# A change to a kernel

A Trainium2 kernel in Tile. Each change is traced through the code before it is run; then its result is given, and at the end why.

## The inputs

From the reference program:

~~~python
D_MODEL = 1024
BATCH = 1
SEQ = 512
DEPTH = 1
HEAD_DIM = 64
D_MIX = D_MODEL
A_HEADS = D_MIX // 2 // HEAD_DIM
A_KV = A_HEADS // 4
B_HEADS = D_MIX // 2 // HEAD_DIM
B_KV = B_HEADS // 4
D_A = A_HEADS * HEAD_DIM
D_B = B_HEADS * HEAD_DIM
KV_A = A_KV * HEAD_DIM
KV_B = B_KV * HEAD_DIM
N_HEADS_TOTAL = A_HEADS + B_HEADS
SWA_WINDOW = 128
ATTN_BLOCK = 128
CMP_LEN = 32
CMP_STRIDE = 16
CMP_HIDDEN = 256
SEL_LEN = 64
SEL_TOPK = 16
NSA_WINDOW = 512
NSA_Q_CHUNK = 32
N_NSA_BRANCHES = 3
N_BUCKETS = 32
MAX_DISTANCE = 128
FORCE_BONUS = 1e4
EPS = 1e-6
PROJ_SIZES = (D_A, KV_A, KV_A, D_A,
              D_B, KV_B, KV_B, KV_B, KV_B, KV_B, KV_B, D_B, B_HEADS * N_NSA_BRANCHES)
D_PROJ = sum(PROJ_SIZES)
kernel_name = "hybrid_swa_sink_nsa_adaln_block"
_drawn_inputs = setup_inputs
def setup_inputs(seed: int = 0) -> dict:
    key = jax.random.key(seed)
    ks = jax.random.split(key, 24)
    nrm = lambda k, shape, s: jax.random.normal(k, shape, jnp.float32) * s
    gain = lambda k, shape: 1.0 + 0.1 * jax.random.normal(k, shape, jnp.float32)
    L = DEPTH
    return {
        "x": nrm(ks[0], (BATCH, SEQ, D_MODEL), 1.0),
        "c": nrm(ks[1], (BATCH, D_MODEL), 1.0),
        "w_ada": nrm(ks[2], (L, D_MODEL, 3 * D_MODEL), 0.5 * D_MODEL ** -0.5),
        "b_ada": nrm(ks[3], (L, 3 * D_MODEL), 0.01),
        "norm_gain": gain(ks[4], (L, D_MODEL)),
        "w_in": nrm(ks[5], (L, D_MODEL, D_PROJ), D_MODEL ** -0.5),
        "b_nsa_gate": nrm(ks[6], (L, B_HEADS * N_NSA_BRANCHES), 0.1),
        "q_gain_a": gain(ks[7], (L, HEAD_DIM)),
        "k_gain_a": gain(ks[8], (L, HEAD_DIM)),
        "sinks": nrm(ks[9], (L, A_HEADS), 1.0),
        "q_gain_b": gain(ks[10], (L, HEAD_DIM)),
        "k_gain_cmp": gain(ks[11], (L, HEAD_DIM)),
        "k_gain_sel": gain(ks[12], (L, HEAD_DIM)),
        "k_gain_win": gain(ks[13], (L, HEAD_DIM)),
        "cmp_pos_k": nrm(ks[14], (L, CMP_LEN, HEAD_DIM), 0.5),
        "cmp_pos_v": nrm(ks[15], (L, CMP_LEN, HEAD_DIM), 0.5),
        "w_cmp_k1": nrm(ks[16], (L, CMP_LEN * HEAD_DIM, CMP_HIDDEN), (CMP_LEN * HEAD_DIM) ** -0.5),
        "w_cmp_k2": nrm(ks[17], (L, CMP_HIDDEN, HEAD_DIM), CMP_HIDDEN ** -0.5),
        "w_cmp_v1": nrm(ks[18], (L, CMP_LEN * HEAD_DIM, CMP_HIDDEN), (CMP_LEN * HEAD_DIM) ** -0.5),
        "w_cmp_v2": nrm(ks[19], (L, CMP_HIDDEN, HEAD_DIM), CMP_HIDDEN ** -0.5),
        "w_out": nrm(ks[20], (L, D_MIX, D_MODEL), D_MIX ** -0.5),
        "rel_bias": nrm(ks[21], (N_BUCKETS, N_HEADS_TOTAL), 0.5),
    }
def setup_inputs(seed=0):
    import zlib
    import numpy as np
    out = dict(_drawn_inputs(seed))
    spreads = {}
    factors = {'b_ada': 8.0,
     'norm_gain': 5.675,
     'b_nsa_gate': 8.0,
     'q_gain_a': 8.0,
     'k_gain_a': 8.0,
     'sinks': 40.15,
     'q_gain_b': 8.0,
     'k_gain_cmp': 8.0,
     'k_gain_sel': 8.0,
     'k_gain_win': 8.0,
     'cmp_pos_k': 8.0,
     'cmp_pos_v': 2.705,
     'w_cmp_k1': 5.355,
     'w_cmp_k2': 5.53,
     'rel_bias': 3.987}
    for name, (base, spread) in spreads.items():
        noise = np.random.default_rng([zlib.crc32(name.encode()), seed]).standard_normal(out[name].shape)
        drawn = base * np.exp(spread * noise) if base else spread * noise
        out[name] = __import__('jax').numpy.asarray(drawn.astype(out[name].dtype))
    for name, factor in factors.items():
        out[name] = (out[name] * factor).astype(out[name].dtype)
    return out
~~~

## The kernel

This version passes the check below. Parts that the changes do not touch are left out, as marked.

~~~python
from contextlib import ExitStack, contextmanager
import numpy as np
import concourse.bass as bass
import concourse.tile as tile
from concourse import mybir
from concourse._compat import with_exitstack
F32 = mybir.dt.float32
F32R = mybir.dt.float32r
I32 = mybir.dt.int32
BF16 = mybir.dt.bfloat16
AF = mybir.ActivationFunctionType
OP = mybir.AluOpType
AX = mybir.AxisListType
PSUM = bass.MemoryType.PSUM
DRAM = bass.MemoryType.DRAM
S, D, HD, NB = 512, 1024, 64, 4
EPS = 1e-6
BIG = 1e30
MAGIC, NEWTON = 0x5F1FFFF9, (0.703952253, 2.38924456)
BUCKET_STARTS = [0, 1, 2, 3, 4, 5, 6, 7, 8, 9, 10, 11, 12, 13, 14, 15, 16, 19, 21, 24, 27, 31, 35, 40,
                 46, 52, 59, 67, 77, 87, 99, 113]
LINE = 640
GW = 280
AHEAD = 6
NT2 = 46
WAIT_L, WAIT_M = 4, (0, 4)
PER_A, PER_B = 3.6, (3.5, 1.6, 7)
NEAR = 256
ND = (9, (0, 0, 0, 0, 0, 1, 1, 0), 2)
NR = 4
LW = 4
PE_MODS = 2
TAIL = """
h111 h121 h211 h221 l111 ha0 l121 ha1 yf3 l211 hy3 s1t1 ly3 h1t1 u0 l221 u0 ya2 u0 ya3 ha2 u0 s1t2
ha3 l1t1 u1 e0 la0 h1t2 la1 la2 la3 p11 e1 s2t1 l1t2 h2t1 s2t2 p16 f11 h122 l2t1 h2t2 yb0 p21 l2t2
# ... lines 36 to 40 left out
def rev(ap):
    dims = [list(e) for e in ap.ap]
    step, n = dims[-1]
    dims[-1] = [-step, n]
    return bass.AP(tensor=ap.tensor, offset=ap.offset + step * (n - 1), ap=dims)
class Stream:
    def __init__(self, gen):
        self.gen, self.done, self.debt = gen, False, 0.0
    def adv(self, us):
        self.debt += us
        while not self.done and self.debt > 0:
            try:
                self.debt -= next(self.gen)
            except StopIteration:
                self.done = True
    def drain(self):
        self.adv(1e9)
@contextmanager
def in_order(tc, after=(), only=None):
    traced = tc.nc.cur_bb.bb.instructions
    n = len(traced)
    last = dict(after)
    yield last
    info = mybir.DependencyInfo(mybir.DependencyClass.NoSync, mybir.DependencyReason.DATA)
    for i in tc.nc.cur_bb.bb.instructions[n:]:
        if only and i.engine not in only:
            continue
        if i.engine in last:
            tc.add_manual_dep(i, last[i.engine].name, info, reason="in_order")
        last[i.engine] = i
@with_exitstack
def hybrid_layer_kernel(ctx, tc, A, out):
    nc = tc.nc
    PE, DVE, ACT, POOL, SP = nc.tensor, nc.vector, nc.scalar, nc.gpsimd, nc.sync
    dram = ctx.enter_context(tc.tile_pool(name="dram", bufs=1, space=DRAM))
    con = ctx.enter_context(tc.tile_pool(name="con", bufs=1))
    t2 = ctx.enter_context(tc.tile_pool(name="t2", bufs=NT2))
    rawp = ctx.enter_context(tc.tile_pool(name="rawp", bufs=5))
    pw = ctx.enter_context(tc.tile_pool(name="pw", bufs=4))
    pwo = ctx.enter_context(tc.tile_pool(name="pwo", bufs=8))
    ot = ctx.enter_context(tc.tile_pool(name="ot", bufs=4))
    sm = ctx.enter_context(tc.tile_pool(name="sm", bufs=2))
    def T2(dt, name):
        return t2.tile([128, S], dt, name=name, tag="t2")
    def rsqrt(v, n, name="n_y"):
        y = sm.tile([128, n], F32, name=name)
        t = sm.tile([128, n], F32, name="n_t")
        DVE.tensor_scalar(y.bitcast(I32), v.bitcast(I32), -0.5, float(MAGIC), op0=OP.mult, op1=OP.add)
        DVE.tensor_tensor(t, y, y, op=OP.mult)
        DVE.scalar_tensor_tensor(t, t, -0.375 * NEWTON[0], v, op0=OP.mult, op1=OP.mult)
        DVE.scalar_tensor_tensor(y, t, 0.375 * NEWTON[0] * NEWTON[1], y, op0=OP.add, op1=OP.mult)
        DVE.tensor_tensor(t, y, y, op=OP.mult)
        DVE.scalar_tensor_tensor(t, t, 64.0 / 9.0, v, op0=OP.mult, op1=OP.mult)
        DVE.scalar_tensor_tensor(t, t, -10.0 / 3.0, t, op0=OP.add, op1=OP.mult)
        DVE.scalar_tensor_tensor(y, t, 5.0, y, op0=OP.add, op1=OP.mult)
        return y
    cT = con.tile([128, 8], F32, name="cT")
    first = con.tile([128, 160], F32, name="first")
    prm, ident = first[:, 0:32], first[:, 32:160]
    rest = con.tile([128, 1223], F32, name="rest")
    sml, anti = rest[:, 0:416], rest[:, 416:544]
    pos = rest[:, 544:576].rearrange("p (a b) -> p a b", a=2)
    w2 = rest[:, 576:832].rearrange("p (a b d) -> p a b d", a=2, b=2)
    cmask = rest[:, 832:960].rearrange("p (a b) -> p a b", a=NB)
    own, tri, far, gains = rest[:, 960:962], rest[:, 962:1090], rest[:, 1090:1218], rest[:, 1218:1223]
    qgb, kgc = sml[:, 128:192], sml[:, 320:384]
    bnsa, sinks = sml[:, 384:408], sml[:, 408:416]
    ones = con.tile([128, 1], F32, name="ones")
    DVE.memset(ones, 1.0)
    ones_sq = con.tile([128, 128], F32, name="ones_sq")
    POOL.memset(ones_sq, 1.0)
    hh = [T2(F32R, f"hh{k}") for k in range(8)]
    hl = [T2(F32R, f"hl{k}") for k in range(8)]
    scrow = con.tile([128, D], F32, name="scrow")
    gate = con.tile([128, 8], F32, name="gate")
    line_d = dram.tile([2, 8, LINE], F32, name="line_d")
    kg = con.tile([128, HD], F32, name="kg")
    kgain = con.tile([128, 3], F32, name="kgain")
    nsink = con.tile([128, 8], F32, name="nsink")
    sc_col = con.tile([128, 8], F32, name="sc_col")
    prm1 = con.tile([128, 8], F32, name="prm1")
    prmg = con.tile([128, 16], F32, name="prmg")
    va = con.tile([128, NB, 128], F32, name="va")
    va_step = con.tile([128, NB - 1, 128], F32, name="va_step")
    vs = con.tile([128, NB, 128], F32, name="vs")
    vw = con.tile([128, NB, 128], F32, name="vw")
    gsig = con.tile([128, NB, 24], F32, name="gsig")
    grev = con.tile([128, NB, 24], F32, name="grev")
# ... lines 129 to 133 left out
    def load_next():
        if pending:
            g, h = pending.pop(0)
            t = rawp.tile([128, 4, GW], F32, name="raw")
            if g[:4] == "gate":
                raws[g, h] = t.rearrange("p a b -> p (a b)")[:, 0:D]
            elif g in OUT:
                raws[g, h] = t.rearrange("p a b -> p (a b)")[:, 0:D]
            else:
                raws[g, h] = t[:, :, 0:A["w_" + g].shape[3]]
            SP.dma_start(raws[g, h], A["w_" + g][h])
    COL = ("kv_cmp", "z_a0", "z_a1", "z_b0", "z_b1", "o0")
    OUT = ("o1", "o2", "o3")
# ... lines 147 to 150 left out
    def split(g, p):
        if g in COL:
            src = raws[g, p % 2][:, :, 128 * (p // 2):128 * (p // 2) + 128]
        else:
            src = raws[g, p // 2][:, 2 * (p % 2):2 * (p % 2) + 2, :]
        sh = [src.shape[1], src.shape[2]]
        view = lambda t: t[:, 0:sh[0] * sh[1]].rearrange("p (k n) -> p k n", k=sh[0])
        wh = view(pw.tile([128, 2 * GW], F32R, name="wh"))
        wl = view(pw.tile([128, 2 * GW], F32R, name="wl"))
        ACT.activation(wh, src, AF.Copy)
        DVE.tensor_tensor(wl, src, wh.bitcast(F32), op=OP.subtract)
        pieces[g, p] = (wh, wl)
        if p == 3 or (p == (2 if g in COL else 1)):
            load_next()
    def split_to(g, p, ahead):
        while split_done[0] < min(len(split_list), split_pos[g, p] + ahead + 1):
            n, q = split_list[split_done[0]]
            if not all((n, h) in raws for h in ((0, 1) if n in COL else (q // 2,))):
                break
            split(n, q)
            split_done[0] += 1
    st = ExitStack()
    stp = st.enter_context(tc.tile_pool(name="stp", bufs=1))
    ps_pj = ctx.enter_context(tc.tile_pool(name="ps_pj", bufs=2, space=PSUM))
    spb = st.enter_context(tc.tile_pool(name="spb", bufs=1, space=PSUM))
    xTp = stp.tile([128, 8, S], F32, name="xTp")
    xT = [xTp[:, k] for k in range(8)]
    ada, wst = {}, {}
    ada_ring = stp.tile([128, NR, 2 * D], F32, name="ada_ring")
    wst_ring = stp.tile([128, NR, 768], F32, name="wst_ring")
    def load_ada(k):
        t = ada_ring[:, k % NR]
        if k < PE_MODS:
            ada[k] = t.rearrange("p (a b c) -> p a b c", a=8, b=2)
            parts = t.rearrange("p (a b) -> p a b", a=4)
            n = k + 1
            for e in range(0, 4, n):
                SP.dma_start(parts[:, e:e + n], A["w_ada_cols"][k, e:e + n].rearrange("a p n -> p a n"))
        else:
            ada[k] = t.rearrange("p (a b) -> p a b", a=2)
            for e in range(2):
                SP.dma_start(ada[k][:, e], A["w_ada_rows"][k - PE_MODS][:, e])
    def load_wst(k):
        wst[k] = wst_ring[:, k % NR]
        SP.dma_start(wst[k], A["w_qkv_a"][k])
    scz = con.tile([128, 8, 32], F32, name="scz")
    macc = {}
    AB = con.tile([128, 8, 2], F32, name="AB")
    def mod_rows(k, es=(0, 1)):
        for e in es:
            factor, start = ((0.5, prm[:, k:k + 1]), (prmg[:, 8 + k:9 + k], prmg[:, k:k + 1]))[e]
            DVE.tensor_tensor_reduce(out=ada[k][:, e], in0=ada[k][:, e], in1=scrow, scale=factor, scalar=start,
                                     op0=OP.mult, op1=OP.add, accum_out=AB[:, k, 1 - e:2 - e])
    def mod_pe(k, between=lambda: None):
        pm = ps_pj.tile([128, 512], F32, name="pj")[:, 0:256]
        for j in range(8):
            c = j % 4
            if j == 4:
                between()
            PE.matmul(pm[32 * c:32 * c + 32, :], scz[:, j, :], ada[k][:, j].rearrange("p a b -> p (a b)"),
                      start=j < 4, stop=j >= 4, skip_group_check=True)
        macc[k] = stp.tile([128, 2, 128], F32, name="macc0", bufs=2)
        ACT.activation(macc[k].rearrange("p a b -> p (a b)"), pm, AF.Copy)
    pj_q = [spb.tile([128, 512], F32, name=f"sq{tb}") for tb in range(4)]
    pj_kv = [spb.tile([128, 2, 256], F32, name=f"skv{p}") for p in range(2)]
    line_raw = rawp.tile([128, 4, GW], F32, name="raw").rearrange("p a b -> p (a b)")
# ... lines 217 to 219 left out
    ws_ring = [[stp.tile([128, 768], F32R, name=f"sw{n}{e}") for e in "hl"] for n in range(3)]
    pcs = {}
    def mod_col(k):
        pc = pcs[k] = ps_pj.tile([128, 512], F32, name="pj")
        for s in range(2):
            PE.matmul(pc[:, s:s + 1], macc[k][:, s, :], ones, start=True, stop=True)
    def mod_ab(k):
        pc = pcs.pop(k)
        DVE.tensor_tensor(AB[:, k, 1:2], pc[:, 0:1], prm[:, k:k + 1], op=OP.add)
        DVE.scalar_tensor_tensor(AB[:, k, 0:1], pc[:, 1:2], prm1[:, k:k + 1], prm[:, 24 + k:25 + k],
                                 op0=OP.add, op1=OP.mult)
    def weights_high(k):
        ws[k] = ws_ring[k % 3]
        ACT.activation(ws[k][0], wst[k], AF.Copy)
    def weights_low(k):
        DVE.tensor_tensor(ws[k][1], wst[k], ws[k][0].bitcast(F32), op=OP.subtract)
    def scaled(k, by, parts=(slice(0, S),)):
        y[k] = xT[k]
        for c in parts:
            DVE.tensor_tensor(y[k][:, c], xT[k][:, c], by[:, c], op=OP.mult)
    def h_high(k, parts=(slice(0, S),)):
        hf[k] = T2(F32, "hf")
        for t in (hh[k], hf[k]):
            for c in parts:
                ACT.activation(t[:, c], y[k][:, c], AF.Identity, bias=AB[:, k, 1:2], scale=AB[:, k, 0:1])
    def h_low(k):
        DVE.tensor_tensor(hl[k], hf[k], hh[k].bitcast(F32), op=OP.subtract)
    def first_proj(k, n, tbs=range(NB)):
        h, w = ((hh[k], ws[k][0]), (hh[k], ws[k][1]), (hl[k], ws[k][0]))[n]
        f, l = k == 0 and n == 0, k == 7 and n == 2
        for tb in tbs:
            lt = h[:, tb * 128:(tb + 1) * 128]
            PE.matmul(pj_q[tb], lt, w[:, 0:512], start=f, stop=l, skip_group_check=True)
            PE.matmul(pj_kv[tb // 2][:, tb % 2, :], lt, w[:, 512:768], start=f and tb % 2 == 0, stop=l,
                      skip_group_check=True)
    with in_order(tc) as begun:
        zero = con.tile([128, 512], BF16, name="zero")
        DVE.memset(zero, 0.0)
        DVE.memset(ada_ring[:, 0, 0:1], 0.0)
        DVE.memset(wst_ring[:, 0, 0:1], 0.0)
        POOL.memset(lsb[0:8, 0:LINE - NEAR], BIG)
        ACT.dma_start(cT, A["cT"])
        ACT.dma_start(first, A["first"])
        for k in range(8):
            SP.dma_start(xT[k], A["xT"][k])
        for k in range(NR):
            load_ada(k)
            load_wst(k)
            if k == 0:
                SP.dma_start(bl, A["bias"])
        for a, b in ((0, 544), (544, 832), (832, 1223)):
            SP.dma_start(rest[:, a:b], A["rest"][:, a:b])
        DVE.memset(scz, 0.0)
        eps = con.tile([128, 1], F32, name="eps")
        root = con.tile([128, NB], F32, name="root")
        DVE.memset(eps, EPS)
        def fillers(n, over=None):
            for _ in range(n):
                l, m = (zero[:, 0:128], zero) if over is None else (over[:, 0:128], over[:, 128:256])
                PE.matmul(pj_kv[0].rearrange("p a b -> p (a b)")[:, 0:m.shape[1]], l, m, start=True, stop=True)
        fillers(ND[0])
        th = con.tile([128, 8], F32, name="th")
        ACT.activation(th, cT, AF.Tanh, scale=0.5)
        ACT.activation(root[:, 0:1], ones, AF.Sqrt)
        DVE.scalar_tensor_tensor(sc_col, th, 1.0, cT, op0=OP.add, op1=OP.mult)
        for e in range(2):
            diag = scrow[:, 512 * e:512 * e + 512].rearrange("p (j q) -> p j q", j=4)
            DVE.tensor_tensor(diag, ident[:, None, :].to_broadcast([128, 4, 128]),
                              sc_col[:, 4 * e:4 * e + 4][:, :, None].to_broadcast([128, 4, 128]), op=OP.mult)
            PE.matmul(pj_q[e], ones_sq, diag.rearrange("p j q -> p (j q)"), start=True, stop=True)
        DVE.tensor_scalar(scz[:, :, 0], sc_col, 0.5, None, op0=OP.mult)
        DVE.tensor_scalar(prm1, prm[:, 8:16], 1.0, None, op0=OP.add)
        DVE.tensor_tensor(prmg[:, 0:8], prm1, prm[:, 24:32], op=OP.mult)
        DVE.tensor_scalar(prmg[:, 8:16], prm[:, 24:32], 0.5, None, op0=OP.mult)
        halves = [slice(0, 256), slice(256, 512)]
        pr = ps_pj.tile([128, 512], F32, name="pj")
        pl = pj_q[3][0:40, 0:NEAR]
        def sums(acc, f, l, tbs=range(NB)):
            for tb in tbs:
                PE.matmul(pr[:, tb:tb + 1], acc[:, tb * 128:(tb + 1) * 128], ones, start=f and tb == 0,
                          stop=l and tb == NB - 1, skip_group_check=True)
        for k in range(8):
            sq = T2(F32, "sq")
            if k in (0, 3, 6):
                sacc = sq
            fillers(ND[1][k], xT[k])
            for n, c in enumerate(halves if k == 7 else [slice(0, S)]):
                ACT.activation(sq[:, c], xT[k][:, c], AF.Square)
                if k not in (0, 3, 6):
                    DVE.tensor_tensor(sacc[:, c], sacc[:, c], sq[:, c], op=OP.add)
                if k == 7:
                    sums(sacc, False, True, (2 * n, 2 * n + 1))
            if k in (2, 5):
                sums(sacc, k == 2, False)
        sx = con.tile([128, NB], F32, name="sx")
        ACT.activation(root, pr[:, 0:NB], AF.Sqrt, scale=1.0 / D, bias=eps)
        DVE.tensor_scalar(sx, pr[:, 0:NB], -0.5 / D, -0.5 * EPS, op0=OP.mult, op1=OP.add)
        rx, t = (con.tile([128, NB], F32, name=n) for n in ("rx", "rt"))
        DVE.reciprocal(rx, root)
        DVE.tensor_tensor(t, rx, rx, op=OP.mult)
        DVE.tensor_tensor(t, t, sx, op=OP.mult)
        DVE.scalar_tensor_tensor(rx, t, 1.5, rx, op0=OP.add, op1=OP.mult)
        for e in range(2):
            ACT.activation(scrow[:, 512 * e:512 * e + 512], pj_q[e], AF.Copy)
        mod_pe(0)
        rbp = ps_pj.tile([128, 512], F32, name="pj")
        for tb in range(NB):
            PE.transpose(rbp[:, tb * 128:(tb + 1) * 128], rx[:, tb:tb + 1].to_broadcast([128, 128]), ident)
        mod_col(0)
        PE.matmul(pl, bl[:, NEAR:NEAR + 40], bl[:, 0:NEAR], start=True, stop=True)
        fillers(ND[2])
        weights_high(0)
        scaled(0, rbp, halves[:1])
        mod_ab(0)
        scaled(0, rbp, halves[1:])
        hf[0] = T2(F32, "hf")
        for c in halves:
            ACT.activation(hh[0][:, c], y[0][:, c], AF.Identity, bias=AB[:, 0, 1:2], scale=AB[:, 0, 0:1])
        ACT.copy(lsb[0:40, LINE - NEAR:LINE], pl)
        ACT.activation(hf[0], y[0], AF.Identity, bias=AB[:, 0, 1:2], scale=AB[:, 0, 0:1])
        weights_low(0)
        scaled(1, rbp)
        h_low(0)
        scaled(2, rbp)
        def new_tile(k):
            if k == 4:
                ACT.activation(root[:, 0:1], ones, AF.Exp)
            h_high(k, halves if k < 4 else (slice(0, S),))
            if k < 7:
                mod_rows(k + 1)
            if k < 3:
                scaled(k + 2, rbp)
            h_low(k)
            if 4 <= k < 7:
                scaled(k + 1, rbp)
            if k < 7:
                weights_high(k + 1)
                weights_low(k + 1)
        for k in range(8):
# ... lines 359 to 361 left out
            elif k == LW:
                for _ in range(5):
                    load_next()
            first_proj(k, 0)
            if k == 0:
                first_proj(0, 1, (0, 1))
                mod_pe(1)
                weights_high(1)
                weights_low(1)
                first_proj(0, 1, (2, 3))
                mod_col(1)
                mod_ab(1)
            else:
                first_proj(k, 1)
            if k < 7:
                new_tile(k + 1)
            if k == 0:
                ACT.copy(lsb[0:8, LINE - NEAR - 128:LINE - NEAR], lsb[0:8, LINE - NEAR:LINE - NEAR + 128])
                ACT.copy(lsb[32:40, 0:LINE - NEAR], lsb[32:40, LINE - NEAR:LINE - NEAR + 1].to_broadcast([8, LINE - NEAR]))
                for a in range(2):
                    SP.dma_start(line_d[a], lsb[32 * a:32 * a + 8, :])
# ... lines 383 to 385 left out
        DVE.scalar_tensor_tensor(kgain[:, 0:1], gains[:, 0:1], -(HD ** -0.5), gains[:, 2:3], op0=OP.mult, op1=OP.mult)
        DVE.scalar_tensor_tensor(kgain[:, 1:3], gains[:, 1:2].to_broadcast([128, 2]), -(HD ** -0.5), gains[:, 3:5],
                                 op0=OP.mult, op1=OP.mult)
        DVE.scalar_tensor_tensor(kg, qgb, HD ** -0.5, kgc, op0=OP.mult, op1=OP.mult)
        DVE.tensor_scalar(nsink, sinks, -1.0, None, op0=OP.mult)
    mp = ctx.enter_context(tc.tile_pool(name="mp", bufs=1))
    def W2(name, shape=(128, 512)):
        return mp.tile(list(shape), F32, name=name, tag="w2", bufs=5)
    qraw = mp.tile([128, NB, 512], F32, name="qraw")
    qsq = [T2(F32, f"qsq{tb}") for tb in range(NB)]
    kraw = T2(F32, "kraw").rearrange("p (t n) -> p t n", t=NB)
    ksq = W2("ksq").rearrange("p (t n) -> p t n", t=NB)
    for tb in range(NB):
        ACT.activation(qsq[tb], pj_q[tb], AF.Square)
    for p in range(2):
        ACT.activation(ksq[:, 2 * p:2 * p + 2], pj_kv[p][:, :, 0:128], AF.Square)
    for p in range(2):
        ACT.activation(kraw[:, 2 * p:2 * p + 2], pj_kv[p][:, :, 0:128], AF.Copy)
    for tb in range(NB):
        ACT.activation(qraw[:, tb], pj_q[tb], AF.Copy)
    for p in range(2):
        ACT.activation(va[:, 2 * p:2 * p + 2, :], pj_kv[p][:, :, 128:256], AF.Copy)
    st.close()
    ps_px = ctx.enter_context(tc.tile_pool(name="ps_px", bufs=1, space=PSUM))
    ps_t = ctx.enter_context(tc.tile_pool(name="ps_t", bufs=2, space=PSUM))
    ps_s = ctx.enter_context(tc.tile_pool(name="ps_s", bufs=2, space=PSUM))
    ps_o = ctx.enter_context(tc.tile_pool(name="ps_o", bufs=1, space=PSUM))
    def PT():
        return ps_t.tile([128, 512], F32, name="pt")
    n_pj = [0]
    def PJ():
        n_pj[0] += 1
        return (ps_px if n_pj[0] % 3 == 0 else ps_pj).tile([128, 512], F32, name="pj")
    def unit_nat(g, tbs, n, bank):
        cost = 3 * max(n, 256) * 0.000425
        for t, tb in enumerate(tbs):
            for k in range(8):
                split_to(g, k // 2, AHEAD)
                wh, wl = pieces[g, k // 2]
                for m, (h, w) in enumerate(((hh[k], wh), (hh[k], wl), (hl[k], wh))):
                    PE.matmul(bank[:, t * n:(t + 1) * n], h[:, tb * 128:(tb + 1) * 128], w[:, k % 2, :],
                              start=k == 0 and m == 0, stop=k == 7 and m == 2)
                yield cost
    def unit_col(g, ch, bank, src=(hh, hl), ahead=AHEAD):
        for k in range(8):
            split_to(g, 2 * ch + k // 4, ahead)
            wh, wl = (x[:, k % 4, :] for x in pieces[g, 2 * ch + k // 4])
            for m, (w, h) in enumerate(((wh, src[0][k]), (wh, src[1][k]), (wl, src[0][k]))):
                PE.matmul(bank, w, h, start=k == 0 and m == 0, stop=k == 7 and m == 2)
            yield 0.65
    chain = {}
    @contextmanager
    def block():
        with in_order(tc, chain, (PE.engine,)) as last:
            yield
        chain.update(last)
    HALF = (slice(0, 64), slice(64, 128))
# ... lines 443 to 445 left out
    for g in range(2):
        kT[0, g] = mp.tile([128, 2, S], F32R, name=f"kT0{g}")
        kTb[g] = mp.tile([128, 2, 2, S], F32R, name=f"kTb{g}")
        for br in range(2):
            kT[1 + br, g] = kTb[g][:, br]
    def sumsq(dst, src, nblk, on_act):
        sq = W2("sq")[:, 0:nblk * HD]
        if on_act:
            ACT.activation(sq.rearrange("p (a b) -> p a b", a=src.shape[1]) if len(src.shape) == 3 else sq,
                           src, AF.Square)
        else:
            POOL.tensor_tensor(sq, src, src, op=OP.mult)
        DVE.tensor_reduce(dst, sq.rearrange("p (b d) -> p b d", d=HD), AX.X, OP.add)
    def rnorm(ssq, n, name="n_y"):
        DVE.tensor_scalar(ssq, ssq, 1.0 / HD, EPS, op0=OP.mult, op1=OP.add)
        return rsqrt(ssq, n, name)
    def q_scale(src, rn, heads):
        qn = W2("qn", (128, 8, HD))
        DVE.tensor_tensor(qn.rearrange("p (t h) d -> p t h d", t=NB), src,
                          rn[:, :, :, None].to_broadcast([128, NB, 2, HD]), op=OP.mult)
        yield 0.0
        pt = PT()
        for tb in range(NB):
            PE.transpose(pt[:, tb * 128:(tb + 1) * 128], qn[:, 2 * tb:2 * tb + 2].rearrange("p a d -> p (a d)"), ident)
        blocks = lambda ap: ap.rearrange("p (t q) -> p t q", t=NB)
        for n, h in enumerate(heads):
            qs[h] = T2(F32R, f"qs{h}")
            high, low, part = blocks(qs[h][HALF[n], :]), blocks(qs[h][HALF[1 - n], :]), rev(blocks(pt[HALF[n], :]))
            ACT.activation(high, part, AF.Copy)
            DVE.tensor_tensor(low, part, high.bitcast(F32), op=OP.subtract)
        yield 0.44
    def k_scale(ty, src, rn):
        kn = W2("kn", (128, 8, HD))
        DVE.tensor_tensor(kn, src.rearrange("p t (g d) -> p (t g) d", d=HD), rn[:, :, None].to_broadcast([128, 8, HD]),
                          op=OP.mult)
        yield 0.0
        pt = PT()
        for t in range(NB):
            PE.transpose(pt[:, t * 128:(t + 1) * 128], kn[:, 2 * t:2 * t + 2].rearrange("p g d -> p (g d)"), ident)
        for g in range(2):
            part, k, w = pt[HALF[g], :], kT[ty, g], kgain[HALF[g], ty:ty + 1]
            for e in (g, 1 - g):
                ACT.activation(k[HALF[e], 0, :], part, AF.Copy, scale=w)
            for e in (g, 1 - g):
                DVE.scalar_tensor_tensor(k[HALF[e], 1, :], part, w, k[HALF[g], 0, :].bitcast(F32), op0=OP.mult,
# ... lines 491 to 493 left out
    def prep_a():
        ss = sm.tile([128, 40], F32, name="ss_a")
        for tb in range(NB):
            DVE.tensor_reduce(ss[:, 8 * tb:8 * tb + 8], qsq[tb].rearrange("p (b d) -> p b d", d=HD), AX.X, OP.add)
        DVE.tensor_reduce(ss[:, 32:40], ksq.rearrange("p t (g d) -> p (t g) d", d=HD), AX.X, OP.add)
        rn = rn_a[0] = rnorm(ss, 40, "n_a")
        yield 0.0
        yield from k_scale(0, kraw, rn[:, 32:40])
        yield from prep_q_a(0)
    def prep_q_a(r):
        pair = lambda ap: ap.rearrange("p (t g r) -> p t g r", t=NB, g=2)[:, :, :, r]
        q4 = qraw.rearrange("p t (g r d) -> p t g r d", g=2, r=4)
        yield from q_scale(q4[:, :, :, r], pair(rn_a[0][:, 0:32]), (r, 4 + r))
    X, vc, PTc = {}, {}, {}
    def cmp_x(kv, bank):
        tt = T2(F32, "cmpt").rearrange("p (g n i) -> p g n i", g=2, i=8)
        for g in range(2):
            for par in range(2):
# ... lines 512 to 515 left out
                else:
                    ACT.activation(dst, src, AF.Copy)
        x = mp.tile([128, 2, 2, 32, 8], F32, name="pp", bufs=3)
        with in_order(tc, begun):
# ... lines 520 to 524 left out
    def cmp_mlp():
        ph = ps_s.tile([128, 512], F32, name="s")
# ... lines 527 to 554 left out
        po = ps_s.tile([128, 512], F32, name="s")
        for hc in range(2):
            PE.matmul(po[0:64, 0:64], sT[:, hc, :], w2[:, 0, hc, :], start=hc == 0, stop=hc == 1)
        pv = ps_s.tile([128, 512], F32, name="s")
        for hc in range(2):
            PE.matmul(pv[:, 0:64], sTv[:, hc].rearrange("p a n -> p (a n)"), w2[:, 1, hc, :], start=hc == 0, stop=hc == 1)
        vd = mp.tile([128, 2, HD], F32, name="vd")
        DVE.tensor_tensor(vd, pv[:, None, 0:64].to_broadcast([128, 2, HD]),
                          own[:, :, None].to_broadcast([128, 2, HD]), op=OP.mult)
        for e in range(2):
            vc[e] = mp.tile([128, 2, HD], F32R, name=f"vc{e}")
        ACT.activation(vc[0], vd, AF.Copy)
        DVE.tensor_tensor(vc[1], vd, vc[0].bitcast(F32), op=OP.subtract)
        kcn = mp.tile([64, 2, HD], F32, name="kcn")
        sq = mp.tile([64, HD], F32, name="kcsq")
        ssk = sm.tile([128, 1], F32, name="ssk")
# ... lines 571 to 578 left out
        kTc = mp.tile([128, 2, 2, 32], F32R, name="kTc")
# ... lines 580 to 584 left out
    def cmp_attn():
        kTc = X["kTc"]
        L = [mp.tile([128, 2, 257], F32, name="pa", bufs=3).rearrange("p a b -> p (a b)")[:, 0:512]
             .rearrange("p (i h n) -> p i h n", i=2, n=32) for _ in range(2)]
        for i in range(NB):
            ps = ps_s.tile([128, 512], F32, name="s")
# ... lines 591 to 601 left out
        for e in range(2):
            Lv = L[e].rearrange("p i h n -> p (i h) n")
            m = sm.tile([128, 16], F32, name="cm")
# ... lines 605 to 608 left out
            dn = sm.tile([128, 16], F32, name="cd")
# ... lines 610 to 632 left out
    def gate_slice(q):
        for h in range(2):
            n, w = 2 * q + h, raws[f"gate{q}", h]
            DVE.tensor_tensor_reduce(out=w, in0=w, in1=scrow, scale=0.5, scalar=prm[:, 16 + n:17 + n],
                                     op0=OP.mult, op1=OP.add, accum_out=gate[:, n:n + 1])
            load_next()
            yield 0.0
    posts = []
    def with_posts(gen):
        for cost in gen:
            if posts:
                c = next(posts[0], None)
                if c is None:
                    posts.pop(0)
                else:
                    cost += c
            yield cost
    def flush_posts():
        while posts:
            yield from posts.pop(0)
    def post_k(ty, kr):
        ss = sm.tile([128, 8], F32, name="ss_k")
        sumsq(ss, kr.rearrange("p t n -> p (t n)"), 8, True)
        rn = rnorm(ss, 8)
        yield from k_scale(ty, kr, rn)
    def post_gate():
        gs = gsig.rearrange("p a b -> p (a b)")
        ACT.activation(gs, gs, AF.Tanh, scale=0.5)
        DVE.tensor_scalar(gs, gs, 0.5, 0.5, op0=OP.mult, op1=OP.add)
        pt = PT()
        PE.matmul(pt[:, 0:96], anti, gs, start=True, stop=True)
        DVE.tensor_copy(grev.rearrange("p a b -> p (a b)"), pt[:, 0:96])
        yield 0.2
    def post_q(qr, half):
        ss = sm.tile([128, 16], F32, name="ss_q")
        for p in range(2):
            sumsq(ss[:, 8 * p:8 * p + 8], qr[:, 2 * p:2 * p + 2].rearrange("p t n -> p (t n)"), 8, True)
        yield 0.0
        rn = rnorm(ss, 16).rearrange("p (t h) -> p t h", t=NB)
        for j in range(2):
            r = 2 * half + j
            yield from q_scale(qr[:, :, 128 * j:128 * j + 128].rearrange("p t (g d) -> p t g d", g=2),
                               rn[:, :, 2 * j:2 * j + 2], (8 + r, 12 + r))
    def cmp_side(kr):
        mlp = cmp_mlp()
        yield next(mlp)
        for _ in range(4):
            yield 0.0
        yield from post_k(1, kr)
        yield from mlp
    def gen1():
        for kv in range(2):
            b = PJ() if kv else ps_o.tile([128, 512], F32, name="po")
# ... lines 686 to 696 left out
        for tb in range(NB):
# ... lines 698 to 704 left out
        for half in range(2):
            qr = mp.tile([128, NB, 256], F32, name="pp", bufs=3)
# ... lines 707 to 716 left out
        ACT.activation(t, b, AF.Tanh, scale=0.5)
        z = W2("sza") if n < 4 else T2(F32, "szb")
        DVE.scalar_tensor_tensor(z, t, 1.0, b, op0=OP.add, op1=OP.mult)
# ... lines 720 to 730 left out
    TOK = (slice(0, 256), slice(256, 512))
    splits = {}
    def high(key, src, h, l):
        splits[key] = src, h, l
        ACT.activation(h, src, AF.Copy)
    def low(key):
        src, h, l = splits[key]
        DVE.tensor_tensor(l, src, h.bitcast(F32), op=OP.subtract)
    def y_full(c, o, z):
        yf[c] = T2(F32, "yf")
        DVE.scalar_tensor_tensor(yf[c], o, 0.5, z, op0=OP.mult, op1=OP.mult)
    def y_high(c):
        yh[c], yl[c] = T2(F32R, f"yh{c}"), T2(F32R, f"yl{c}")
        high(("y", c), yf[c], yh[c], yl[c])
        if c >= 4:
            r = c - 4
            for n, d, e in (("11", r, 0), ("12", c, 0), ("22", c, 1)):
                yp[n, r] = [x[d][:, TOK[e]] for x in (yh, yl)]
    def make_y(c, o, z):
        y_full(c, o, z)
        y_high(c)
        low(("y", c))
    def y_sums(r, second):
        (a0, a1), (b0, b1) = ([yf[c][:, t] for t in TOK] for c in (r, 4 + r))
        if not second:
            s12 = sums_y[r, 0] = T2(F32, "s12")
            DVE.tensor_tensor(s12[:, TOK[0]], a1, b1, op=OP.add)
            DVE.tensor_tensor(s12[:, TOK[1]], s12[:, TOK[0]], a0, op=OP.subtract)
        else:
            s34 = sums_y[r, 1] = T2(F32, "s34")
            DVE.tensor_tensor(s34[:, TOK[1]], b0, sums_y[r, 0][:, TOK[1]], op=OP.subtract)
            DVE.tensor_tensor(s34[:, TOK[0]], a0, a1, op=OP.subtract)
    def sums_high(r, second):
        t = [T2(F32R, n) for n in ("ysh", "ysl")]
        high(("s", r, second), sums_y[r, second], *t)
        for n, e in zip((("s1", "s2"), ("s3", "s4"))[second], TOK):
            yp[n, r] = [x[:, e] for x in t]
    sums_w = {}
    def w_block(g, p):
        if p[0] == "t":
            return sums_w[g, p]
        return raws[g, int(p[0]) - 1][:, 512 * int(p[1]) - 512:512 * int(p[1])]
    def w_sum(g, p):
        sums_w[g, p] = ot.tile([128, 512], F32, name="ot")
        a, b = {"t1": ("12", "11"), "t2": ("22", "t1"), "t3": ("22", "12"), "t4": ("21", "t2")}[p]
        DVE.tensor_tensor(sums_w[g, p], w_block(g, a), w_block(g, b), op=OP.subtract)
    def w_high(g, p):
        t = [pwo.tile([128, 512], F32R, name=n) for n in ("woh", "wol")]
        high((g, p), w_block(g, p), *t)
        pieces[g, p] = [x.rearrange("p (k n) -> p k n", k=4) for x in t]
    def gen2():
        posts.append(cmp_attn())
        for n in range(8):
            b = PJ()
            yield from with_posts(unit_col(f"z_{'ab'[n // 4]}{n % 4 // 2}", n % 2, b))
            posts.insert(0, post_z(n, b))
            if n in (1, 3):
                posts.append(gate_slice(2 + n // 2))
        yield from flush_posts()
    bias = {}
    def load_bias_a(r):
        t = mp.tile([128, 2, 256], F32, name="bias", bufs=4)
        src = line_d[0, r:r + 1, :]
        SP.dma_start(t, bass.AP(tensor=src.tensor, offset=src.offset + 256, ap=[[1, 128], [4 * LINE, 2], [1, 256]]))
        bias["a", r] = t
    def load_bias_b(r):
        for g in range(2):
            t = mp.tile([128, 512], F32, name="bias", bufs=4)
            src = line_d[1, 4 * g + r:4 * g + r + 1, :]
            SP.dma_start(t, bass.AP(tensor=src.tensor, offset=src.offset, ap=[[1, 128], [1, 512]]))
            bias["b", r, g] = t
    def slot_scores_both(sl, P):
        r = sl["id"][1]
        nm = sm.tile([128, 2, 2], F32, name="nm2", bufs=2)
        dn = sm.tile([128, 2, 2], F32, name="dn2", bufs=2)
        for g in range(2):
            ps = ps_s.tile([128, 512], F32, name="s")[:, 0:256].rearrange("p (b k) -> p b k", b=2)
# ... lines 808 to 817 left out
    def slot_scores(sl):
# ... lines 819 to 821 left out
        P = mp.tile([128, 2, 257], F32, name="pa", bufs=3) if kind == "a" else mp.tile([128, 2, 512], F32, name="pp", bufs=3)
# ... lines 823 to 825 left out
        nm = sm.tile([128, 2], F32, name="nm", bufs=4)
        dn = sm.tile([128, 2], F32, name="dn", bufs=4)
        if kind == "a":
            scores_a(r, i, lo, P, nm)
            P = P[:, :, 0:129]
        else:
            for g in range(2):
                ps = ps_s.tile([128, 512], F32, name="s")[:, 0:w]
# ... lines 834 to 838 left out
            P = P[:, :, 0:w]
# ... lines 840 to 842 left out
    def scores_a(r, i, lo, P, nm):
        ps = ps_s.tile([128, 512], F32, name="s").rearrange("p (g e k) -> p g e k", g=2, e=2)
# ... lines 845 to 857 left out
    def slot_scale(sl):
# ... lines 859 to 861 left out
        if br == 3:
            rr = sm.tile([128, 2, 2], F32, name="rr2", bufs=2)
# ... lines 864 to 869 left out
        rr = sm.tile([128, 2], F32, name="rr", bufs=4)
# ... lines 871 to 879 left out
    def slot_trans(sl):
# ... lines 881 to 883 left out
        if nb <= 2:
            T = T2(F32, "ptT").rearrange("p (g b q) -> p g b q", g=2, b=2)
# ... lines 886 to 895 left out
        else:
            sl["T"] = []
            for g in range(2):
                T = T2(F32, "ptT").rearrange("p (b q) -> p b q", b=4)
# ... lines 900 to 905 left out
    def slot_pv(sl):
        kind, r, br, i = sl["id"]
        if (kind, r) not in po:
            po[kind, r] = ps_o.tile([128, 512], F32, name="po")
# ... lines 910 to 981 left out
    def gen12():
        yield from gen1()
        yield from gen2()
# ... lines 985 to 992 left out
    fins = {}
    while ("o3", 0) not in raws:
        load_next()
    for g in (1, 2, 3):
        for ch in range(2):
            n = 2 * g + ch
            fins[n] = mp.tile([128, S], F32, name="fin", tag="fx", bufs=6)
            tok = slice(0, S) if g == 3 else TOK[1]
            if g == 3 or ch == 0:
                SP.dma_start(fins[n][:, tok], A["xT"][n][:, tok])
    P_OUT = {"1": ("r", "11", "11", True, 0, 0), "2": ("v", "s1", "t1", True, 1, 1), "3": ("r", "s2", "t2", False, 1, 0),
             "4": ("v", "s4", "22", False, 1, 0), "5": ("r", "s3", "t3", False, 1, 1), "6": ("w", "12", "21", True, 0, 0),
             "7": ("r", "22", "t4", False, 0, 1)}
    last_pe = lambda: [i for i in tc.nc.cur_bb.bb.instructions if i.engine == PE.engine][-1]
    bank = [PJ(), PJ()]
    units = [unit_col("o0", n, bank[n], (yh, yl), 0) for n in range(2)]
    parts, traced = {}, {}
    def add_x(n, tok):
        POOL.dma_start(fins[n][:, tok], A["xT"][n][:, tok], accum_op=OP.add)
    def product(g, k):
        p, src, w, new, _, _ = P_OUT[k]
        if new:
            parts[g, p] = {"r": PJ, "v": lambda: ps_s.tile([128, 512], F32, name="s"), "w": PT}[p]()[:, 0:256]
        wh, wl = pieces["o" + g, w]
        for r in range(4):
            h, l = yp[src, r]
            for m, (a, b) in enumerate(((wh, h), (wh, l), (wl, h))):
                PE.matmul(parts[g, p], a[:, r, :], b, start=new and r == 0 and m == 0, stop=r == 3 and m == 2,
                          skip_group_check=True)
    def collect(g, k):
        p, _, _, _, ch, t = P_OUT[k]
        n = 2 * int(g) + ch
        f = fins[n][:, TOK[t]]
        if g != "3" and k in "123":
            ACT.activation(f, parts[g, p], AF.Copy, scale=gate[:, n:n + 1])
        else:
            DVE.scalar_tensor_tensor(f, parts[g, p], gate[:, n:n + 1], f, op0=OP.mult, op1=OP.add)
# ... lines 1030 to 1042 left out
    def plain(n):
        f = W2("fin")
        ACT.activation(f, bank[n], AF.Copy, scale=gate[:, n:n + 1])
        POOL.dma_start(f, A["xT"][n], accum_op=OP.add)
        SP.dma_start(out[n], f)
    def step(op, a, b):
# ... lines 1049 to 1083 left out
def _layout(inp):
    g = lambda n: np.asarray(inp[n])
    a = {}
    cc = np.ascontiguousarray
    a["xT"] = cc(g("x")[0].T.reshape(8, 128, S))
    halves = lambda t: cc(t.reshape(t.shape[0], 2, 4, t.shape[2]).transpose(1, 0, 2, 3))
    wa = g("w_ada")[0].reshape(8, 128, 3, 8, 128)[:, :, 0:2, 0:PE_MODS]
    a["w_ada_cols"] = cc(wa.reshape(4, 2, 128, 2, PE_MODS, 128).transpose(4, 0, 2, 1, 3, 5).reshape(PE_MODS, 4, 128, 512))
    wr = g("w_ada")[0].reshape(D, 3, 8, 128)
    a["w_ada_rows"] = cc(wr[:, 0:2, PE_MODS:].transpose(2, 3, 1, 0))
    for q in range(4):
        a[f"w_gate{q}"] = cc(wr[:, 2, 2 * q:2 * q + 2].transpose(1, 2, 0))
    w = g("w_in")[0].reshape(8, 128, -1)
    kp = lambda cols: halves(w[:, :, cols].transpose(1, 0, 2))
    ar = np.arange
    a["w_qkv_a"] = cc(w[:, :, 0:768])
    a["w_kv_cmp"] = kp(ar(1792, 2048))
    a["w_kv_sel"] = kp(ar(2048, 2304))
    a["w_kv_win_g"] = kp(np.concatenate([ar(2304, 2560), ar(3072, 3096)]))
    pair = lambda r: np.concatenate([ar(64 * r, 64 * r + 64), ar(256 + 64 * r, 256 + 64 * r + 64)])
    a["w_q_b0"], a["w_q_b1"] = (kp(1280 + np.concatenate([pair(2 * q), pair(2 * q + 1)])) for q in range(2))
    for n, base in (("a", 768), ("b", 2560)):
        for q in range(2):
            a[f"w_z_{n}{q}"] = kp(base + np.concatenate([pair(2 * q), pair(2 * q + 1)]))
    rows = np.concatenate([pair(r) for r in range(4)] + [512 + pair(r) for r in range(4)])
    wo = g("w_out")[0][rows].reshape(8, 128, 4, 256)
    for q in range(4):
        a[f"w_o{q}"] = halves(wo[:, :, q].transpose(1, 0, 2)) if q < 1 else cc(
            wo[:, :, q].reshape(2, 4, 128, 2, 128).transpose(0, 2, 3, 1, 4).reshape(2, 128, D))
    for n, name in enumerate(("w_cmp_k1", "w_cmp_v1")):
        a[f"w_cmp{n}"] = cc(g(name)[0].reshape(4, 4, 128, 256).transpose(0, 2, 1, 3))
    eye = np.eye(128, dtype=np.float32)
    a["cT"] = cc(g("c").reshape(8, 128).T)
    a["first"] = cc(np.concatenate([g("b_ada").reshape(24, 128).T, g("norm_gain").reshape(8, 128).T, eye], axis=1))
    smalls = np.concatenate([g(n)[0] for n in ("q_gain_a", "k_gain_a", "q_gain_b", "k_gain_sel", "k_gain_win",
                                               "k_gain_cmp", "b_nsa_gate", "sinks")])
    pair_col = lambda n: np.tile(g(n)[0], 2)[:, None]
    pos = np.stack([g("cmp_pos_k")[0].reshape(16, 128), g("cmp_pos_v")[0].reshape(16, 128)]).transpose(2, 0, 1)
    w2 = np.stack([g("w_cmp_k2")[0].reshape(2, 128, 64), g("w_cmp_v2")[0].reshape(2, 128, 64)]).transpose(2, 0, 1, 3)
    t = np.arange(S).reshape(NB, 128).T[::-1, :, None]
    own = (np.arange(128)[:, None] // 32 % 2 == np.arange(2)[None, :]).astype(np.float32)
    now = np.triu(np.ones((128, 128), np.float32))
    cmask = np.where(16 * np.arange(32)[None, None, :] + 31 <= t, 0.0, -BIG).astype(np.float32)
    a["rest"] = cc(np.concatenate([np.broadcast_to(smalls, (128, 416)), eye[::-1], pos.reshape(128, -1),
                                   w2.reshape(128, -1), cmask.reshape(128, -1), own,
                                   now, now[:, ::-1].T < 1]
                                  + [pair_col(n) for n in ("q_gain_a", "q_gain_b", "k_gain_a", "k_gain_sel", "k_gain_win")],
                                  axis=1).astype(np.float32))
    dist = NEAR // 2 - 1 - np.arange(NEAR)
    bucket = np.searchsorted(BUCKET_STARTS, np.maximum(dist, 0), side="right") - 1
    ok = dist >= 0
    bias = np.zeros((33, NEAR + 40), np.float32)
    bias[bucket[ok], np.nonzero(ok)[0]] = -1.0
    bias[32, np.nonzero(~ok)[0]] = BIG
    for n in range(2):
        bias[0:32, NEAR + 32 * n:NEAR + 32 * n + 8] = g("rel_bias")[:, 8 * n:8 * n + 8]
        bias[32, NEAR + 32 * n:NEAR + 32 * n + 8] = 1.0
    a["bias"] = bias
    return a
def kernel(**inputs):
    import concourse.bacc as bacc
    from concourse.bass_utils import run_bass_kernel_spmd
    nc = bacc.Bacc("TRN2", target_bir_lowering=False, num_devices=1)
    arrays, aps = {}, {}
    for name, arr in _layout(inputs).items():
        arrays[f"in_{name}"] = arr
        aps[name] = nc.dram_tensor(f"in_{name}", arr.shape, mybir.dt.from_np(arr.dtype), kind="ExternalInput").ap()
    out = nc.dram_tensor("out_dram", (8, 128, S), F32, kind="ExternalOutput").ap()
    with tile.TileContext(nc, auto_bufs=True) as tc:
        hybrid_layer_kernel(tc, aps, out)
    r = run_bass_kernel_spmd(nc, [arrays], core_ids=[0])
    return np.ascontiguousarray(r.results[0]["out_dram"].reshape(D, S).T).reshape(1, S, D)
~~~

## The check

Each version is built for the chip and then run in the instruction-level simulator with its race detector on. The run must end, and the outputs must be finite and agree with the reference within bounds. A version can fail by a data race, a semaphore race, a deadlock, NaN or inf, wrong values, a read of memory that it has not written, or a refusal by the build. The simulator fills memory that was never written with NaN and refuses most reads of bytes that still belong to an earlier tile. Tile gives a tile its slot at its first write; tiles of one tag take their slots in the order in which the code first writes them, while other ready work may be reordered; a deadlock over slots is found when the kernel is built.

## Change 1, to the kernel above

~~~diff
--- before.py
+++ after.py
@@ -26,7 +26,7 @@
 WAIT_L, WAIT_M = 4, (0, 4)
 PER_A, PER_B = 3.6, (3.5, 1.6, 7)
 NEAR = 256
-ND = (9, (0, 0, 0, 0, 0, 1, 1, 0), 2)
+ND = (9, (0, 0, 0, 2, 3, 3, 2, 0), 2, 3)
 NR = 4
 LW = 4
 PE_MODS = 2
@@ -94,9 +94,8 @@
         DVE.scalar_tensor_tensor(t, t, -10.0 / 3.0, t, op0=OP.add, op1=OP.mult)
         DVE.scalar_tensor_tensor(y, t, 5.0, y, op0=OP.add, op1=OP.mult)
         return y
-    cT = con.tile([128, 8], F32, name="cT")
-    first = con.tile([128, 160], F32, name="first")
-    prm, ident = first[:, 0:32], first[:, 32:160]
+    first = con.tile([128, 168], F32, name="first")
+    cT, prm, ident = first[:, 0:8], first[:, 8:40], first[:, 40:168]
     rest = con.tile([128, 1223], F32, name="rest")
     sml, anti = rest[:, 0:416], rest[:, 416:544]
     pos = rest[:, 544:576].rearrange("p (a b) -> p a b", a=2)
@@ -258,7 +257,6 @@
         DVE.memset(ada_ring[:, 0, 0:1], 0.0)
         DVE.memset(wst_ring[:, 0, 0:1], 0.0)
         POOL.memset(lsb[0:8, 0:LINE - NEAR], BIG)
-        ACT.dma_start(cT, A["cT"])
         ACT.dma_start(first, A["first"])
         for k in range(8):
             SP.dma_start(xT[k], A["xT"][k])
@@ -267,67 +265,73 @@
             load_wst(k)
             if k == 0:
                 SP.dma_start(bl, A["bias"])
-        for a, b in ((0, 544), (544, 832), (832, 1223)):
+        for a, b in ((0, 416), (416, 832), (832, 1090), (1090, 1223)):
             SP.dma_start(rest[:, a:b], A["rest"][:, a:b])
         DVE.memset(scz, 0.0)
         eps = con.tile([128, 1], F32, name="eps")
         root = con.tile([128, NB], F32, name="root")
         DVE.memset(eps, EPS)
-        def fillers(n, over=None):
+        def fillers(n, behind=None):
+            l = zero[:, 0:128] if behind is None else behind.bitcast(BF16)[:, 0:128]
             for _ in range(n):
-                l, m = (zero[:, 0:128], zero) if over is None else (over[:, 0:128], over[:, 128:256])
-                PE.matmul(pj_kv[0].rearrange("p a b -> p (a b)")[:, 0:m.shape[1]], l, m, start=True, stop=True)
+                PE.matmul(pj_kv[0].rearrange("p a b -> p (a b)"), l, zero, start=True, stop=True)
         fillers(ND[0])
-        th = con.tile([128, 8], F32, name="th")
-        ACT.activation(th, cT, AF.Tanh, scale=0.5)
-        ACT.activation(root[:, 0:1], ones, AF.Sqrt)
-        DVE.scalar_tensor_tensor(sc_col, th, 1.0, cT, op0=OP.add, op1=OP.mult)
-        for e in range(2):
-            diag = scrow[:, 512 * e:512 * e + 512].rearrange("p (j q) -> p j q", j=4)
-            DVE.tensor_tensor(diag, ident[:, None, :].to_broadcast([128, 4, 128]),
-                              sc_col[:, 4 * e:4 * e + 4][:, :, None].to_broadcast([128, 4, 128]), op=OP.mult)
-            PE.matmul(pj_q[e], ones_sq, diag.rearrange("p j q -> p (j q)"), start=True, stop=True)
-        DVE.tensor_scalar(scz[:, :, 0], sc_col, 0.5, None, op0=OP.mult)
-        DVE.tensor_scalar(prm1, prm[:, 8:16], 1.0, None, op0=OP.add)
-        DVE.tensor_tensor(prmg[:, 0:8], prm1, prm[:, 24:32], op=OP.mult)
-        DVE.tensor_scalar(prmg[:, 8:16], prm[:, 24:32], 0.5, None, op0=OP.mult)
+        ACT.activation(root[:, 0:1], ones, AF.Ln)
         halves = [slice(0, 256), slice(256, 512)]
         pr = ps_pj.tile([128, 512], F32, name="pj")
         pl = pj_q[3][0:40, 0:NEAR]
-        def sums(acc, f, l, tbs=range(NB)):
-            for tb in tbs:
+        def sums(acc, f, l):
+            for tb in range(NB):
                 PE.matmul(pr[:, tb:tb + 1], acc[:, tb * 128:(tb + 1) * 128], ones, start=f and tb == 0,
                           stop=l and tb == NB - 1, skip_group_check=True)
+        def silu_row():
+            ex = con.tile([128, 8], F32, name="ex")
+            ACT.activation(ex, cT, AF.Exp, scale=-1.0)
+            DVE.tensor_scalar(ex, ex, 0.5, 0.5, op0=OP.mult, op1=OP.add)
+            DVE.reciprocal(ex, ex)
+            DVE.tensor_tensor(sc_col, ex, cT, op=OP.mult)
+            for j in range(8):
+                PE.transpose(pj_q[j // 4][:, 128 * (j % 4):128 * (j % 4) + 128],
+                             sc_col[:, j:j + 1].to_broadcast([128, 128]), ident)
+            DVE.tensor_scalar(scz[:, :, 0], sc_col, 0.5, None, op0=OP.mult)
+        def constants():
+            DVE.tensor_scalar(prm1, prm[:, 8:16], 1.0, None, op0=OP.add)
+            DVE.tensor_tensor(prmg[:, 0:8], prm1, prm[:, 24:32], op=OP.mult)
+            DVE.tensor_scalar(prmg[:, 8:16], prm[:, 24:32], 0.5, None, op0=OP.mult)
         for k in range(8):
-            sq = T2(F32, "sq")
-            if k in (0, 3, 6):
+            sq = stp.tile([128, S], F32, name="sacc") if k == 4 else T2(F32, "sq")
+            if k % 4 == 0:
                 sacc = sq
-            fillers(ND[1][k], xT[k])
             for n, c in enumerate(halves if k == 7 else [slice(0, S)]):
                 ACT.activation(sq[:, c], xT[k][:, c], AF.Square)
-                if k not in (0, 3, 6):
+                if k % 4:
                     DVE.tensor_tensor(sacc[:, c], sacc[:, c], sq[:, c], op=OP.add)
-                if k == 7:
-                    sums(sacc, False, True, (2 * n, 2 * n + 1))
-            if k in (2, 5):
-                sums(sacc, k == 2, False)
+            if k == 1:
+                silu_row()
+            if k == 4:
+                constants()
+            fillers(ND[1][k], xT[k])
+            if k == 3:
+                sums(sacc, True, False)
+        sums(sacc, False, True)
+        for e in range(2):
+            ACT.activation(scrow[:, 512 * e:512 * e + 512], pj_q[e], AF.Copy)
         sx = con.tile([128, NB], F32, name="sx")
-        ACT.activation(root, pr[:, 0:NB], AF.Sqrt, scale=1.0 / D, bias=eps)
+        ACT.activation(root, pr[:, 0:NB], AF.Ln, scale=1.0 / D, bias=eps)
         DVE.tensor_scalar(sx, pr[:, 0:NB], -0.5 / D, -0.5 * EPS, op0=OP.mult, op1=OP.add)
         rx, t = (con.tile([128, NB], F32, name=n) for n in ("rx", "rt"))
-        DVE.reciprocal(rx, root)
+        ACT.activation(rx, root, AF.Exp, scale=-0.5)
         DVE.tensor_tensor(t, rx, rx, op=OP.mult)
         DVE.tensor_tensor(t, t, sx, op=OP.mult)
         DVE.scalar_tensor_tensor(rx, t, 1.5, rx, op0=OP.add, op1=OP.mult)
-        for e in range(2):
-            ACT.activation(scrow[:, 512 * e:512 * e + 512], pj_q[e], AF.Copy)
         mod_pe(0)
+        fillers(ND[2])
         rbp = ps_pj.tile([128, 512], F32, name="pj")
         for tb in range(NB):
             PE.transpose(rbp[:, tb * 128:(tb + 1) * 128], rx[:, tb:tb + 1].to_broadcast([128, 128]), ident)
         mod_col(0)
         PE.matmul(pl, bl[:, NEAR:NEAR + 40], bl[:, 0:NEAR], start=True, stop=True)
-        fillers(ND[2])
+        fillers(ND[3])
         weights_high(0)
         scaled(0, rbp, halves[:1])
         mod_ab(0)
@@ -365,8 +369,8 @@
             first_proj(k, 0)
             if k == 0:
                 first_proj(0, 1, (0, 1))
+                weights_high(1)
                 mod_pe(1)
-                weights_high(1)
                 weights_low(1)
                 first_proj(0, 1, (2, 3))
                 mod_col(1)
@@ -1113,8 +1117,8 @@
     for n, name in enumerate(("w_cmp_k1", "w_cmp_v1")):
         a[f"w_cmp{n}"] = cc(g(name)[0].reshape(4, 4, 128, 256).transpose(0, 2, 1, 3))
     eye = np.eye(128, dtype=np.float32)
-    a["cT"] = cc(g("c").reshape(8, 128).T)
-    a["first"] = cc(np.concatenate([g("b_ada").reshape(24, 128).T, g("norm_gain").reshape(8, 128).T, eye], axis=1))
+    a["first"] = cc(np.concatenate([g("c").reshape(8, 128).T, g("b_ada").reshape(24, 128).T,
+                                    g("norm_gain").reshape(8, 128).T, eye], axis=1))
     smalls = np.concatenate([g(n)[0] for n in ("q_gain_a", "k_gain_a", "q_gain_b", "k_gain_sel", "k_gain_win",
                                                "k_gain_cmp", "b_nsa_gate", "sinks")])
     pair_col = lambda n: np.tile(g(n)[0], 2)[:, None]
~~~

### Trace

1. The diff, hunk by hunk.
   - `ND` becomes `(9, (0,0,0,2,3,3,2,0), 2, 3)`.
   - `first` grows to 168 columns, and `cT`, `prm` and `ident` become views of it.
   - The separate `cT` DMA goes.
   - `rest` is loaded in four ranges instead of three.
   - `fillers` takes `behind`, bitcasts it to BF16 as stationary, always streams `zero`, and writes bank `pj_kv[0]`.
   - Tanh and the `ones_sq` products become `silu_row`: Exp, reciprocal and eight transposes into `pj_q[0..1]`.
   - The square sums become two groups of four in `pr`, with tile 4 in a new `stp` tile `sacc`.
   - `root` and `rx` use Ln and Exp.
   - The `scrow` copies move before `root`.
   - `weights_high(1)` moves before `mod_pe(1)`.
   - `_layout` packs `c` into `first`.

2. Does the packing agree? The host concatenates 8 columns of `c`, 24 of `b_ada`, 8 of gain and 128 of `eye`, which makes 168. The views are 0:8, 8:40 and 40:168, so `prm[:, 24:32]` is still the gain. One DMA, `ACT.dma_start(first, A["first"])`, writes every byte before the readers traced later, and Tile supplies the wait.

3. Do the `rest` ranges leave a hole? 0–416, 416–832, 832–1090 and 1090–1223 abut and reach 1223. `anti` (416:544) and `tri` (962:1090) each lie inside one piece. Closed by the list itself.

4. Is `sc_col` the same number? Formerly it was (tanh(c/2)+1)·c, which is 2·silu(c). Now `ex` is e^(-c), then 0.5·ex+0.5, then the reciprocal 2/(1+e^(-c)), times `cT`: again 2·silu(c). `scz[:, :, 0]` still halves it, and `mod_rows` still applies 0.5.

5. Is `scrow` the same? The old product put `sc_col[q, j]` in every row at column 128j+q. Now the input to transpose j is `sc_col[:, j:j+1]` broadcast, so out[i, q] = `sc_col[q, j]`. For j=0 this is bank `pj_q[0]` columns 0:128; for j=4, `pj_q[1]` columns 0:128; for j=7, `pj_q[1]` columns 384:512. The copies into `scrow` follow all eight in the code and read what they wrote. `pl` lies in `pj_q[3]`, a different bank. `first_proj(0, 0)` overwrites these banks later, behind the copies.

6. Square sums. k=0 starts `sacc`, k=1,2,3 add, and `sums(sacc, True, False)` runs at k=3: tb=0 starts the bank, and tb=1..3 find clear bits and overwrite. k=4 takes the `stp` tile, k=5,6 add, and k=7 adds both halves. The final `sums(sacc, False, True)` adds to the set bits. The Trainium skill's PSUM page gives exactly this clear, overwrite and add rule. All eight tiles are counted once.

7. Could `rx` be wrong? `root` = ln(sum/D + eps), and exp(-0.5·root) is the inverse root. `sx` = -0.5(sum/D + eps), and the Newton line gives rx·(1.5 + sx·rx²), as before. The early `Ln` of `ones` writes a finite 0 that is later overwritten. Closed.

8. PSUM tag `pj` has two slots: `pr`, `pm`, `rbp`, then `pc`. `rbp` needs `pr` released, by Ln on ACT and `sx` on DVE, both traced earlier. `pc` needs the copy of `pm` into `macc`, traced inside `mod_pe(0)`. At k=0, `pm` for `mod_pe(1)` takes the slot freed by `mod_ab(0)`, while `rbp` stays. Moving `weights_high(1)` ahead only puts an independent ACT copy first. In the in-order lists no instruction waits on a later one.

9. Tag `t2` loses one tile, replaced by 2 KiB in `stp`. The new tile's last reader is the final `sums`, before `st.close()`. Lines allocating in other pools are left out and `auto_bufs=True` is set, so no full space total is formed; the growth is small.

10. `fillers`: is the operand legal? `xT[k]` is [128, 512] F32. Bitcast it has 1024 BF16 columns, of which 128 are used, against `zero` [128, 512] BF16. The output is 512 fp32 columns, one bank. Legal, and the DMA into `xT[k]` is a tracked producer.

11. What are its values? 128 BF16 columns are 64 fp32 words; every second column is the low 16 bits of a word. Those bits are mantissa tail, read as a sign, 8 exponent bits and 7 mantissa bits. The exponent is all ones for about 1 pattern in 256. 128 × 64 = 8192 low halves hold about 32 such patterns per tile, each Inf or NaN as BF16. `x` is a normal draw whose factor list leaves it unscaled, so its tails are not zeros.

12. Does the zero moving operand cancel them? NaN·0 and Inf·0 are NaN. Each affected stationary column gives an output row of `pj_kv[0]` that is NaN across 512 columns. The first trip is k=3 with two fillers; k=4 and k=5 have three each and k=6 two. The old form used fp32 reads of the same words, which stay finite.

13. Do the NaNs reach the output? `fillers(2)` and `fillers(3)` after `mod_pe(0)` and `pl` use `zero` for both operands with `start=True`, so the bank is overwritten with 0. Then `first_proj(0, 0)` starts tb=0 and overwrites tb=1 where bits are clear. No engine reads `pj_kv[0]` in between. The NaN is therefore confined to intermediate PSUM.

14. Weighing. Arithmetic, layout, ordering and slots close. The one certain abnormality on every schedule is NaN produced by the matmuls of step 12, ahead of any other result. The output would survive it by step 13; a check that also looks at intermediate values would stop there. The forecast is NaN on the way, at the k=3 fillers, with substantial doubt because those values are discarded.

Verdict before the run: it produces NaN or inf (chance of passing: 45 in 100).

### Result

The version produced NaN or inf.

~~~text
NonfiniteError: the PE array's copy of I-215's weights has 32 nan elements, 0.1953125%
~~~

## Trying a fix

Steps 11 and 12 found this: the stationary operand of `fillers(ND[1][k], xT[k])` includes low float32 halves. The 32 nan elements, 0.1953125% of 128 × 128, sit in the array's weights copy. The repair tried here supplies finite BF16 weights that still depend on `xT[k]`.

~~~diff
--- before.py
+++ after.py
@@ -273,5 +273,6 @@
         DVE.memset(eps, EPS)
         def fillers(n, behind=None):
-            l = zero[:, 0:128] if behind is None else behind.bitcast(BF16)[:, 0:128]
+            l = zero[:, 0:128] if behind is None else (
+                behind.bitcast(BF16)[:, 0:256].rearrange("p (n e) -> p n e", e=2)[:, :, 1])
             for _ in range(n):
                 PE.matmul(pj_kv[0].rearrange("p a b -> p (a b)"), l, zero, start=True, stop=True)
~~~

Element 1 of each pair is the high half of a float32 word: its sign, exponent and top mantissa bits, finite for every finite `x`. Its product with `zero` is zero, and the wait on the load of `xT[k]` stays. The operand keeps 128 columns but steps by two elements, which the build could refuse. No tile grows, so space is unchanged. The remaining risk is a fault in the new Ln, Exp or transpose code that the stop hid. Chance of passing: 85 in 100.

The patched version passed the check.

The pass confirms that finite stationary weights remove the stop, and that the build accepts a stationary operand stepping two elements; the patched version was not run on a chip. The patch cures the fault: no low half is read, and each filler still waits for `xT[k]`. It gives up only the contiguous read of the weights. The other printed `fillers` calls read `zero`, so none of them needs mending.

## Why change 1 failed

The rule comes from the message: the checker refuses non-finite elements in a plain matmul's weights copied into the PE array, even where the product is discarded. Before the change the fillers ran only at k=5 and k=6, and there `over[:, 0:128]` read these words among its 128 as fp32, which are finite.

On a chip the result would likely survive. The printed lines show no reader of `pj_kv[0]` before the zero fillers and `first_proj` rewrite it, and the Trainium skill's PSUM page says that a matmul which starts a group overwrites. Not run on a chip.

The trace in hindsight. Step 11 decided it: "8192 low halves hold about 32 such patterns per tile". The result settles the doubt left in steps 13 and 14: the checker stops on NaN weights although the products they feed are discarded. It stopped at the weights copy, before the product with `zero` that step 12 computes. That the k=3 filler is the instruction named stays likely, since the message gives only I-215. Step 9 closed without a total; the patched version keeps the new `stp` tile and passed. The pass showed no second fault behind the first.

To carry over. When a plain matmul's stationary operand becomes a bitcast of fp32 data to BF16, count the low halves whose exponent bits are all ones; this checker rejects non-finite elements in a plain matmul's weights even when the product is discarded.
